# A change to a kernel

A Trainium2 kernel in Tile. Each change is traced through the code before it is run; then its result is given, and at the end why.

## The inputs

From the reference program:

~~~python
D_MODEL = 1024
BATCH = 1
SEQ = 256
DEPTH = 1
CHUNK = 64
Q_BLOCK = 128
EPS = 1e-6
ROPE_THETA = 10000.0
DA_HEADS = 4
DA_HEAD_DIM = 64
DA_V_DIM = 2 * DA_HEAD_DIM
DA_QK_WIDTH = DA_HEADS * 2 * DA_HEAD_DIM
DA_WIDTH = DA_HEADS * DA_V_DIM
HG_HEADS = 4
HG_KEY_DIM = 128
HG_V_DIM = 128
HG_WIDTH = HG_HEADS * HG_KEY_DIM
N_BRANCHES = 2
IN_SPLITS = [DA_QK_WIDTH, DA_QK_WIDTH, DA_WIDTH,
             HG_WIDTH, HG_WIDTH, HG_HEADS * HG_V_DIM, HG_HEADS * HG_V_DIM,
             D_MODEL, D_MODEL]
IN_COLS = sum(IN_SPLITS)
N_EXPERTS = 32
TOP_K = 4
D_EXPERT = D_MODEL
SWIGLU_LIMIT = 7.0
SWIGLU_ALPHA = 1.702
MOE_BLOCK = 256
kernel_name = "hybrid_diffattn_hgrn2_moe_block"
_drawn_inputs = setup_inputs
def setup_inputs(seed: int = 0) -> dict:
    key = jax.random.key(seed)
    ks = jax.random.split(key, 32)
    nrm = lambda k, shape, s: jax.random.normal(k, shape, jnp.float32) * s
    gain = lambda k, shape: 1.0 + 0.05 * jax.random.normal(k, shape, jnp.float32)
    L, D, E = DEPTH, D_MODEL, N_EXPERTS
    return {
        "x": nrm(ks[0], (BATCH, SEQ, D), 1.0),
        "c": nrm(ks[1], (BATCH, D), 1.0),
        "w_mod": nrm(ks[2], (L, D, 6 * D), 0.5 * D ** -0.5),
        "b_mod": nrm(ks[3], (L, 6 * D), 0.02),
        "norm_pre_mix": gain(ks[4], (L, D)),
        "norm_post_mix": gain(ks[5], (L, D)),
        "w_in": nrm(ks[6], (L, D, IN_COLS), D ** -0.5),
        "da_lambda_q1": nrm(ks[7], (L, DA_HEAD_DIM), 0.1),
        "da_lambda_k1": nrm(ks[8], (L, DA_HEAD_DIM), 0.1),
        "da_lambda_q2": nrm(ks[9], (L, DA_HEAD_DIM), 0.1),
        "da_lambda_k2": nrm(ks[10], (L, DA_HEAD_DIM), 0.1),
        "da_subln": gain(ks[11], (L, DA_V_DIM)),
        "hg_lb_logits": nrm(ks[12], (L + 1, HG_WIDTH), 0.1),
        "hg_norm": gain(ks[13], (L, HG_V_DIM)),
        "w_branch_a": nrm(ks[14], (L, DA_WIDTH, D), DA_WIDTH ** -0.5),
        "w_branch_b": nrm(ks[15], (L, HG_HEADS * HG_V_DIM, D), (HG_HEADS * HG_V_DIM) ** -0.5),
        "w_out": nrm(ks[16], (L, D, D), D ** -0.5),
        "norm_pre_ffn": gain(ks[17], (L, D)),
        "norm_post_ffn": gain(ks[18], (L, D)),
        "router_w": nrm(ks[19], (L, D, E), D ** -0.5),
        "router_b": nrm(ks[20], (L, E), 0.01),
        "w_gate_up": nrm(ks[21], (L, E, D, 2 * D_EXPERT), D ** -0.5),
        "b_gate_up": nrm(ks[22], (L, E, 2 * D_EXPERT), 0.02),
        "w_down": nrm(ks[23], (L, E, D_EXPERT, D), D_EXPERT ** -0.5),
        "b_down": nrm(ks[24], (L, E, D), 0.02),
    }
def setup_inputs(seed=0):
    import zlib
    import numpy as np
    out = dict(_drawn_inputs(seed))
    spreads = {}
    factors = {'da_lambda_q1': 2.699,
     'da_lambda_k1': 3.796,
     'da_lambda_q2': 8.0,
     'da_lambda_k2': 7.882,
     'hg_lb_logits': 5.893,
     'norm_post_ffn': 3.997,
     'router_b': 3.634,
     'b_gate_up': 8.0,
     'b_down': 8.0}
    for name, (base, spread) in spreads.items():
        noise = np.random.default_rng([zlib.crc32(name.encode()), seed]).standard_normal(out[name].shape)
        drawn = base * np.exp(spread * noise) if base else spread * noise
        out[name] = __import__('jax').numpy.asarray(drawn.astype(out[name].dtype))
    for name, factor in factors.items():
        out[name] = (out[name] * factor).astype(out[name].dtype)
    return out
~~~

## The kernel

This version passes the check below. Parts that the changes do not touch are left out, as marked.

~~~python
import math
from collections import deque
from contextlib import ExitStack, nullcontext
import numpy as np
import concourse.bass as bass
import concourse.tile as tile
from concourse import mybir
from concourse.masks import make_identity
from concourse._compat import with_exitstack
F32 = mybir.dt.float32
F32R = mybir.dt.float32r
BF16 = mybir.dt.bfloat16
I32 = mybir.dt.int32
AF = mybir.ActivationFunctionType
ALU = mybir.AluOpType
AX = mybir.AxisListType
ET = mybir.EngineType
PSUM = bass.MemoryType.PSUM
P = 128
D = 1024
S = 256
KD = D // P
NT = S // P
NE = 32
TOPK = 4
DFF = 1024
H = 4
EPS = 1e-6
LIMIT = 7.0
# ... lines 30 to 40 stand in the diff
LASTS = 27
NEG = float(np.finfo(np.float32).min)
@with_exitstack
def kernel_body(ctx, tc, a, out):
    nc = tc.nc
    const = ctx.enter_context(tc.tile_pool(name="const", bufs=1, side="left"))
    arena = ctx.enter_context(tc.tile_pool(name="arena", bufs=1, side="left"))
    small = ctx.enter_context(tc.tile_pool(name="small", bufs=4, side="left"))
    lctx = ExitStack()
    late = lctx.enter_context(tc.tile_pool(name="late", bufs=1, side="right"))
    psa = ctx.enter_context(tc.tile_pool(name="psa", bufs=4, space=PSUM))
    psb = ctx.enter_context(tc.tile_pool(name="psb", bufs=2, space=PSUM))
    psc = ctx.enter_context(tc.tile_pool(name="psc", bufs=2, space=PSUM))
    def bank(pool, *shape):
        t = pool.tile([P, 512], F32, name="bank")
        if not shape:
            return t
        if len(shape) == 2:
            return t[:, : shape[0] * shape[1]].rearrange("p (a b) -> p a b", b=shape[1])
        return t[:, : shape[0]]
    piece = lambda i, dt=F32: (arena if i < NA else mo).tile([P, 2048], dt, name="piece", tag=f"ar{i}", bufs=1)
    held = {}
    def ar(i):
        if i not in held:
            held[i] = piece(i)
        return held[i]
    slots = deque()
    def use(*pieces):
        slots.clear()
        slots.extend(pieces)
    def chunk(src, *shape):
        v = part(spot(), 0, *shape)
        nc.sync.dma_start(v, src)
        return v
    def spot():
        slots.rotate(-1)
        return piece(slots[-1])
    def part(t, off, *shape):
        t = ar(t) if isinstance(t, int) else t
        v = t[:, off : off + int(np.prod(shape))]
        if len(shape) == 2:
            return v.rearrange("p (a b) -> p a b", b=shape[1])
        if len(shape) == 3:
            return v.rearrange("p (a b c) -> p a b c", b=shape[1], c=shape[2])
        return v
# ... lines 86 to 92 left out
    def split(v, n, m, order=False):
        hi = late.tile([P, 2048], F32R, name="hi", bufs=3).rearrange("p (a b) -> p a b", b=m)
        (seq if order else now)(A, lambda: nc.scalar.copy(hi, v))
# ... lines 96 to 99 left out
    def split_between(v, m, before):
        hi = late.tile([P, 2048], F32R, name="hi", bufs=3).rearrange("p (a b) -> p a b", b=m)
        lo = piece(parts[0], F32R).rearrange("p (a b) -> p a b", b=m)
        parts.rotate(-1)
        for i in range(2):
            before(i)
            h = slice(2 * i, 2 * i + 2)
            seq(A, lambda: nc.scalar.copy(hi[:, h], v[:, h]))
            seq(V, lambda: nc.vector.tensor_tensor(lo[:, h], v[:, h], hi[:, h].bitcast(F32), ALU.subtract))
        return hi, lo
    def mm3(out, lhs, rhs, start, stop):
        (ah, al), (bh, bl) = lhs, rhs
        nc.tensor.matmul(out, ah, bh, start=start, stop=False, skip_group_check=True)
        nc.tensor.matmul(out, ah, bl, start=False, stop=False, skip_group_check=True)
        return nc.tensor.matmul(out, al, bh, start=False, stop=stop, skip_group_check=True)
    rows = lambda ap, r0, n: ap[r0 : r0 + n * P, :].rearrange("(k p) n -> p k n", p=P)
    as_rows = lambda ap: ap.rearrange("(r q) -> r q", q=P)
    one_row = lambda ap: ap.rearrange("(o q) -> o q", o=1)
    x = const.tile([P, NT, D], F32, name="x")
# ... lines 119 to 124 left out
    vec_rows += [(8 * i, 8 * i + 8, n) for i, n in enumerate(("norm_pre_mix", "norm_pre_ffn", "norm_post_mix", "norm_post_ffn"))]
    def mod_loads(h, between=()):
        ws, between = [], list(between)
        for i in range(KD // 2):
            w = part(piece(slots.popleft()), 0, 2, 2, 512)
            for m in range(2):
                nc.sync.dma_start(w[:, m], rows(a["w_mod"], 2 * P * i, 2)[:, :, 512 * (2 * m + h) : 512 * (2 * m + h + 1)])
# ... lines 132 to 138 left out
    ident = const.tile([P, P], F32, name="ident")
    make_identity(nc, ident)
# ... lines 141 to 145 left out
    nc.gpsimd.affine_select(out=lower, in_=ones, pattern=[[1, P]], compare_op=ALU.is_gt, fill=0.0,
                            base=0, channel_multiplier=-1)
    iota = const.tile([P, S + CA], F32, name="iota")
    nc.gpsimd.iota(iota, pattern=[[1, S + CA]], base=1, channel_multiplier=0, allow_small_or_imprecise_dtypes=True)
    xn2 = const.tile([P, NT, D], F32, name="xn2")
    acc = const.tile([P, NT, D], F32, name="acc")
    gw2 = const.tile([P, KD], F32, name="gw2")
    s2 = late.tile([P, D], F32, name="s2")
    bgu = const.tile([96, 2 * DFF], BF16, name="bgu")
    sel = const.tile([96, NE], BF16, name="sel")
# ... lines 156 to 159 left out
    posm = const.tile([P, NT, NE], F32, name="posm")
    gates = const.tile([P, NT, NE], F32, name="gates")
    counts = const.tile([1, NE + 1], I32, name="counts")
    homes = {"s0": (0, 0), "s1": (0, 1024), "s3": (1, 0), "s7": (1, 1024), "s4": (7, 0), "s8": (7, 1024),
             "s2": (s2, 0), "sx0": (xn2[:, 0], 0), "sx1": (xn2[:, 1], 0), "s5": (acc[:, 0], 0), "s6": (acc[:, 1], 0)}
    home = lambda n, *shape: part(*homes[n], *shape)
    t4 = lambda n: home(n, H, S)
    turn = {}
    def rot(n, *shape):
        t, off, size, bufs = {"t0": (4, 0, 512, 2), "t1": (4, 1024, 512, 2), "t2": (5, 0, 512, 2), "at": (5, 1024, 256, 2)}[n]
        turn[n] = (turn.get(n, -1) + 1) % bufs
        return part(t, off + size * turn[n], *shape)
    def rstd_of(ss, n, dim):
        v = small.tile([P, 8], F32, name="rs_v")[:, :n]
        r = small.tile([P, 8], F32, name="rs_r")[:, :n]
        nc.vector.tensor_scalar(v, ss, 1.0 / dim, EPS, ALU.mult, ALU.add)
        nc.gpsimd.tensor_tensor(r, v, mhalf[:, :n], ALU.pow)
        return r
    def square_mean(junk, v, ms):
        return nc.scalar.activation(junk, v, AF.Square, scale=D**-0.5, accum_out=ms)
    def rstd_of_halves(ms, order=False):
        v = small.tile([P, 1], F32, name="rh_v")
        r = small.tile([P, 1], F32, name="rh_r")
        (seq if order else now)(V, lambda: nc.vector.scalar_tensor_tensor(v, ms[:, 0:1], EPS, ms[:, 1:2], ALU.add, ALU.add))
        nc.gpsimd.tensor_tensor(r, v, mhalf[:, 0:1], ALU.pow)
        return r
    pt = bank(psb, KD)
    nc.tensor.transpose(pt, crow, ident[0:KD, 0:KD])
    csil = late.tile([P, KD], F32, name="csil")
    first = nc.scalar.activation(csil, pt, AF.Sigmoid)
    nc.vector.tensor_tensor(csil, pt, csil, ALU.mult)
    csx = late.tile([P, KD, 32], F32, name="csx")
    nc.vector.tensor_copy(csx, csil.unsqueeze(2).to_broadcast([P, KD, 32]))
    ssx = late.tile([P, NT], F32, name="ssx")
    with tc.issue_after(first.ins):
        for t in range(NT):
            nc.scalar.activation(part(2, t * D, D), x[:, t], AF.Square, accum_out=ssx[:, t : t + 1])
    rx = rstd_of(ssx, NT, D)
# ... lines 198 to 200 left out
    def mod_part(pm, i, w):
        for j in range(4):
            last = nc.tensor.matmul(pm[32 * j : 32 * j + 32], csx[:, 2 * i + j % 2], w[:, j // 2, j % 2], start=i == 0, stop=i == KD // 2 - 1)
        return last
    def mod_half(h, pm):
        m = late.tile([P, 512], F32, name="modrow")
        seq(A, lambda: nc.scalar.copy(m, pm))
        ptm = bank(psb, 4, P)
        for i in range(4):
            seq(T, lambda: nc.tensor.transpose(ptm[:, i], m[:, i * P : (i + 1) * P], ident))
        src = ptm.rearrange("p i (m k r) -> p k m i r", m=2, k=2)[..., 0]
        of_half = lambda v: v.rearrange("p (m k) -> p m k", m=2)[:, :, 4 * h : 4 * h + 4]
        seq(V, lambda: nc.vector.tensor_tensor(of_half(modc[:, 0:16]), src[:, 0], of_half(b_sh1_sc1), ALU.add))
        seq(V, lambda: nc.vector.tensor_tensor(of_half(modc[:, 0:16]), of_half(modc[:, 0:16]), src[:, 1], ALU.add))
        ks = slice(4 * h, 4 * h + 4)
        seq(V, lambda: nc.vector.scalar_tensor_tensor(sa1[:, ks], sc1[:, ks], 1.0, npm[:, ks], ALU.add, ALU.mult))
    def transposed_cols(src, kp, pool):
        ph = bank(pool, 2, S)
        for k in range(2):
            for t in range(NT):
                nc.tensor.transpose(ph[:, k, t * P : (t + 1) * P], src[:, t, (2 * kp + k) * P : (2 * kp + k + 1) * P], ident)
        return ph
    hTh, hTl = (part(piece(i, F32R), 0, KD, S) for i in (14, 15))
    def normed(kp, ph, engine):
        f = late.tile([P, 512], F32, name="f", bufs=2).rearrange("p (k s) -> p k s", k=2)
        for i in range(2):
            ki = slice(2 * kp + i, 2 * kp + i + 1)
            if engine is A:
                seq(A, lambda: nc.scalar.activation(f[:, i], ph[:, i], AF.Identity, bias=sh1[:, ki], scale=sa1[:, ki]))
            else:
                seq(V, lambda: nc.vector.tensor_scalar(f[:, i], ph[:, i], sa1[:, ki], sh1[:, ki], ALU.mult, ALU.add))
        return f
    def normed_split(kp, f):
        ks = slice(2 * kp, 2 * kp + 2)
        seq(A, lambda: nc.scalar.copy(hTh[:, ks], f))
        seq(V, lambda: nc.vector.tensor_tensor(hTl[:, ks], f, hTh[:, ks].bitcast(F32), ALU.subtract))
    def win_chunk(i, kh):
        return chunk(rows(a["w_in"], 512 * kh, 4)[:, :, 512 * i : 512 * (i + 1)], 4, 512)
# ... lines 239 to 242 left out
    def proj(w):
        pp = [bank(psa) for t in range(NT)]
        for kh, (wh, wl) in enumerate(w):
            for t in range(NT):
                ts = slice(t * P, (t + 1) * P)
                for k in range(4):
                    K = 4 * kh + k
                    mm3(pp[t], (hTh[:, K, ts], hTl[:, K, ts]), (wh[:, k], wl[:, k]), K == 0, K == KD - 1)
        return pp
    def proj_T(pp, kh, w, hs=range(H), ks=range(4)):
        wh, wl = w
        for h in hs:
            hs = slice(h * P, (h + 1) * P)
            for k in ks:
                K = 4 * kh + k
                last = mm3(pp[h // 2][:, h % 2], (wh[:, k, hs], wl[:, k, hs]), (hTh[:, K], hTl[:, K]), K == 0 and h % 2 == 0, K == KD - 1)
        return last
    pm = bank(psb)
    for i, w in enumerate(mods[:3]):
        seq(T, lambda: mod_part(pm, i, w))
    pt = bank(psb, P)
    seq(T, lambda: nc.tensor.transpose(pt, vec, ident))
    seq(V, lambda: nc.vector.tensor_copy(cols, pt))
# ... lines 266 to 278 left out
    seq(V, lambda: nc.vector.tensor_tensor(lb, lbe[:, 0], lbe[:, 1], ALU.add))
    seq(V, lambda: nc.vector.reciprocal(lb, lb))
    seq(V, lambda: nc.vector.tensor_tensor(lb, lb, lbe[:, 0], ALU.mult))
    seq(V, lambda: nc.vector.tensor_scalar(olb, lb, -1.0, 1.0, ALU.mult, ALU.add))
    seq(T, lambda: mod_part(pm, 3, mods[3]))
    ph = [transposed_cols(xn2, kp, psc) for kp in (0, 1)]
    mod_half(0, pm)
    f = [normed(kp, ph[kp], V) for kp in (0, 1)]
    pf, pq = ([bank(psa, 2, S) for hp in range(2)] for i in range(2))
    use(8, 9, 10)
    wf = split_between(win_chunk(4, 0), 512, lambda kp: normed_split(kp, f[kp]))
# ... lines 290 to 296 left out
    ph = [transposed_cols(xn2, kp, psc) for kp in (2, 3)]
    pm = bank(psb)
# ... lines 299 to 308 left out
    f = [normed(kp, ph[kp - 2], e) for kp, e in ((2, A), (3, V))]
# ... lines 310 to 312 left out
    for i, n in enumerate(("da_lambda_q1", "da_lambda_q2", "da_lambda_k1", "da_lambda_k2")):
# ... lines 314 to 329 left out
    def vec_sum(c0, rest):
# ... lines 331 to 339 left out
        def last():
            if rest is gate1:
                return gate1(ga)
            pc = bank(psb, KD)
# ... lines 344 to 363 left out
    def gate1(ga):
        for n in range(2):
            ns = slice(512 * n, 512 * (n + 1))
            nc.vector.tensor_tensor(ga[32 * n : 32 * n + 1, ns], ga[32 * n : 32 * n + 1, ns], brow[32 * n : 32 * n + 1], ALU.add)
            pg = bank(psb)
# ... lines 369 to 376 left out
        for _ in range(min(n, len(side))):
            side.popleft()()
    def roped(w, dst):
        pp = proj(w)
        for t in range(NT):
            t1, t2 = rot("t0", 8, 2, 32), rot("t1", 8, 2, 32)
            p4 = pp[t].rearrange("p (g z r) -> p g z r", g=8, z=2)
            cs = rope[:, 0, t].rearrange("p (z r) -> p z r", z=2)
# ... lines 385 to 450 left out
    for t, pp in enumerate(proj(w)):
# ... lines 452 to 481 left out
    for t, pp in enumerate(proj(win(2))):
# ... lines 483 to 485 left out
    for b in range(NT):
# ... lines 487 to 509 left out
        for h in range(H):
            nc.vector.scalar_tensor_tensor(ab[:, h], pb[:, h, 1], cf[:, h : h + 1], pb[:, h, 0], ALU.mult, ALU.add)
        an.append(ab)
        den.append(ri)
    def head_rstd(src):
        sq5 = rot("t1", 512)
        ss = small.tile([P, H], F32, name="ssb")
        nc.scalar.activation(sq5, src.rearrange("p h v -> p (h v)"), AF.Square)
        nc.vector.tensor_reduce(ss, sq5.rearrange("p (h v) -> p h v", h=H), AX.X, ALU.add)
        return rstd_of(ss, H, P)
    sg = home("s2", NT, 512)
    for t, pg in enumerate(proj(win(6))):
        nc.scalar.activation(sg[:, t], pg, AF.Sigmoid)
        nc.vector.tensor_tensor(sg[:, t], pg, sg[:, t], ALU.mult)
    aside(2)
    yb = home("s4", NT, 512)
    for t in range(NT):
        po = bank(psc, H, P)
        for h in range(H):
            hs = slice(h * P, (h + 1) * P)
            nc.tensor.matmul(po[:, h], AT[:, t, h], vi[:, t, hs], start=True, stop=False, skip_group_check=True)
            for n in range(2 * t, 2 * t + 2):
                if n:
                    r0 = (n % 2) * CH
                    nc.tensor.matmul(po[r0 : r0 + CH, h], qt[:, h, n * CH : (n + 1) * CH], St[:, n - 1, h], start=False, stop=True, skip_group_check=True)
        r = head_rstd(po)
        for h in range(H):
            hs = slice(h * P, (h + 1) * P)
            nc.vector.scalar_tensor_tensor(yb[:, t, hs], po[:, h], r[:, h : h + 1], sg[:, t, hs], ALU.mult, ALU.mult)
    siga, sigb = xn2, acc
    def gate(i, dst, n):
        for t, pp in enumerate(proj(win(i))):
            nc.scalar.activation(dst[:, t, 512 * n : 512 * (n + 1)], pp, AF.Sigmoid)
    gate(7, siga, 0)
    aside(3)
    ya = home("s0", NT, 512)
    for b in range(NT):
        po = bank(psc, H, P)
        for h in range(H):
            pat = bank(psb, b + 1, P)
            for s in range(b + 1):
                nc.tensor.transpose(pat[:, s], an[b][:, h, s * P : (s + 1) * P], ident)
            at = rot("at", b + 1, P)
            nc.scalar.copy(at, pat)
            for s in range(b + 1):
                nc.tensor.matmul(po[:, h], at[:, s], va[:, s, h * P : (h + 1) * P], start=s == 0, stop=s == b)
        oo = rot("t0", H, P)
        for h in range(H):
            nc.vector.tensor_scalar(oo[:, h], po[:, h], den[b][:, h, 0:1], None, ALU.mult)
# ... lines 559 to 561 left out
    def transposed_y(src, i, scale):
        dst = piece(i, F32R)
        dh, dl = part(dst, 0, H, S), part(dst, 1024, H, S)
        for t in range(NT):
            ts = slice(t * P, (t + 1) * P)
            pr = bank((psb, psc)[t], H, P)
            for h in range(H):
                nc.tensor.transpose(pr[:, h], src[:, t, h * P : (h + 1) * P], ident)
            f = late.tile([P, 512], F32, name="f", bufs=2).rearrange("p (h s) -> p h s", h=H)
            nc.scalar.activation(f, pr, AF.Copy, scale=scale)
            nc.scalar.copy(dh[:, :, ts], f)
# ... lines 573 to 578 left out
    for i, t in enumerate((3, 5, 2)):
        slots.insert(2 + i, t)
    gate(9, sigb, 0)
    yT.append(transposed_y(ya, 6, subs))
    for i, t in enumerate((4, 0)):
        slots.insert(4 + i, t)
# ... lines 585 to 587 left out
    for n in range(2):
        ns = slice(512 * n, 512 * (n + 1))
        wb, wa = [split(chunk(rows(a[w], 0, 4)[:, :, ns], 4, 512), 4, 512) for w in ("w_branch_b", "w_branch_a")]
        for t in range(NT):
            ts = slice(t * P, (t + 1) * P)
            for (wh, wl), (yh, yl), sig in ((wb, yT[0], sigb), (wa, yT[1], siga)):
                pp = bank(psa)
                for h in range(H):
                    last = mm3(pp, (yh[:, h, ts], yl[:, h, ts]), (wh[:, h], wl[:, h]), h == 0, h == H - 1)
                nc.vector.tensor_tensor(sig[:, t, ns], pp, sig[:, t, ns], ALU.mult)
            nc.vector.tensor_tensor(siga[:, t, ns], siga[:, t, ns], sigb[:, t, ns], ALU.add)
        if n == 0:
            with tc.issue_after(last.ins):
                side.popleft()()
    mg = siga
    slots.insert(2, 1)
    slots.insert(3, 6)
    mTh, mTl = hTh, hTl
    for kp in range(KD // 2):
        ph = transposed_cols(mg, kp, psa)
        ks = slice(2 * kp, 2 * kp + 2)
        nc.scalar.copy(mTh[:, ks], ph)
        nc.vector.tensor_tensor(mTl[:, ks], ph, mTh[:, ks].bitcast(F32), ALU.subtract)
    py = [[bank(psa) for n in range(2)] for t in range(NT)]
    junk = lambda: late.tile([P, 512], BF16, name="junk", bufs=2)
    my = late.tile([P, NT, 2], F32, name="my")
    mx = late.tile([P, NT, 2], F32, name="mx")
    def w_out_half(n):
        ns = slice(512 * n, 512 * (n + 1))
        wo = [split(chunk(rows(a["w_out"], 512 * kh, 4)[:, :, ns], 4, 512), 4, 512) for kh in range(2)]
        def times(t, ks):
            ts = slice(t * P, (t + 1) * P)
            for K in ks:
                wh, wl = wo[K // 4]
                last = mm3(py[t][n], (mTh[:, K, ts], mTl[:, K, ts]), (wh[:, K % 4], wl[:, K % 4]), K == 0, K == KD - 1)
            return last
        return times
    def square(t, n):
        return square_mean(junk(), py[t][n], my[:, t, n : n + 1])
    def gated(t, n):
        return nc.vector.tensor_tensor(py[t][n], py[t][n], gw1[:, 512 * n : 512 * (n + 1)], ALU.mult)
    rwm = late.tile([P, KD, NE], F32, name="rwm")
    lg, top = const.tile([P, NT, NE], F32, name="lg"), const.tile([P, NT, 8], F32, name="top")
    mask = const.tile([P, NT, NE], F32, name="mask")
    hT2 = [acc[:, t].rearrange("p (k s) -> p k s", k=KD) for t in range(NT)]
    def router_weights():
        nc.vector.tensor_tensor(rwm, rw, sa2.unsqueeze(2).to_broadcast([P, KD, NE]), ALU.mult)
        pl = bank(psb, NE)
        for k in range(KD):
            nc.tensor.matmul(pl, sh2[:, k : k + 1].to_broadcast([P, P]), rw[:, k], start=k == 0, stop=k == KD - 1)
        nc.vector.tensor_tensor(rb, pl, rb, ALU.add)
    def residual(t, n, r):
        ns = slice(512 * n, 512 * (n + 1))
        seq(V, lambda: nc.vector.scalar_tensor_tensor(x[:, t, ns], py[t][n], r, x[:, t, ns], ALU.mult, ALU.add))
        seq(A, lambda: square_mean(junk(), x[:, t, ns], mx[:, t, n : n + 1]))
    def rstd(ms):
        r = small.tile([P, 1], F32, name="rh_r")
        v = small.tile([P, 1], F32, name="rh_v")
        seq(V, lambda: nc.vector.scalar_tensor_tensor(v, ms[:, 0:1], EPS, ms[:, 1:2], ALU.add, ALU.add))
        nc.gpsimd.tensor_tensor(r, v, mhalf[:, 0:1], ALU.pow)
        return r
    def transposed_x(t, n):
        ph = bank(psc, 4, P)
        for k in range(4):
            seq(T, lambda: nc.tensor.transpose(ph[:, k], x[:, t, (4 * n + k) * P : (4 * n + k + 1) * P], ident))
        return ph
    def logits(t, between=lambda k: None):
        pl = bank(psb, NE)
# ... lines 656 to 659 left out
    def largest(t, pl, r2):
        seq(V, lambda: nc.vector.scalar_tensor_tensor(lg[:, t], pl, r2, rb, ALU.mult, ALU.add))
        seq(V, lambda: nc.vector.max(top[:, t], lg[:, t]))
        seq(V, lambda: nc.vector.memset(top[:, t, TOPK:8], BIG))
        rep = late.tile([P, NE], F32, name="rep", bufs=2)
        seq(V, lambda: nc.vector.match_replace(rep, top[:, t], lg[:, t], -BIG))
        seq(V, lambda: nc.vector.tensor_tensor(mask[:, t], rep, lg[:, t], ALU.not_equal))
    def slots_of(t):
        pr = bank(psb, NE)
# ... lines 669 to 687 left out
    seq(A, lambda: nc.scalar.copy(hT2[0][:, 0:4], ph[0]))
# ... lines 689 to 699 left out
    seq(A, lambda: nc.scalar.copy(hT2[1][:, 4:8], ph[1]))
    r21 = rstd(mx[:, 1])
    largest(0, pl0, r20)
    for t, r2 in enumerate((r20, r21)):
# ... lines 704 to 706 left out
    put = lambda t, pr: seq(V, lambda: nc.vector.scalar_tensor_tensor(posm[:, t], pr, 1.0, mask[:, t], ALU.add, ALU.mult))
# ... lines 708 to 710 left out
    prc = bank(psb, NE)
    for t in range(NT):
        seq(T, lambda: nc.tensor.matmul(prc, ones, mask[:, t], start=t == 0, stop=t == NT - 1))
    def count():
        seq(V, lambda: nc.vector.tensor_copy(counts[:, 0:NE], prc[0:1]))
        seq(V, lambda: nc.vector.tensor_reduce(counts[:, NE : NE + 1], prc[0:1], AX.X, ALU.max))
    def softmax():
        for t in range(NT):
            nv = small.tile([P, 1], F32, name="nv")
            nc.vector.tensor_scalar(nv, top[:, t, 0:1], -1.0, None, ALU.mult)
            ex = small.tile([P, NE], F32, name="ex", bufs=2)
            nc.scalar.activation(ex, lg[:, t], AF.Exp, bias=nv)
            nc.vector.tensor_tensor(ex, ex, mask[:, t], ALU.mult)
            gs = small.tile([P, 1], F32, name="gs")
            nc.vector.tensor_reduce(gs, ex, AX.X, ALU.add)
            nc.vector.reciprocal(gs, gs)
            nc.vector.tensor_scalar(gates[:, t], ex, gs, None, ALU.mult)
    for i, t in enumerate((14, 15, 11, 12, 13, 7)):
        slots.insert(2 + i, t)
    lctx.close()
    mo = ctx.enter_context(tc.tile_pool(name="mo", bufs=2, side="right", reuse_waits="tile"))
    for i in range(NM):
        slots.insert(8 + i, NA + i)
    nc.gpsimd.memset(acc, 0.0)
    def down_bias():
        p = spot()[0:NE]
        bdn, gT = part(p, 0, D), part(p, D, S)
        nc.sync.dma_start(bdn, a["b_down"])
        def turn():
            pg = bank(psc, S)
            for t in range(NT):
                last = nc.tensor.transpose(pg[0:NE, t * P : (t + 1) * P], gates[:, t], ident)
            nc.scalar.copy(gT, pg[0:NE])
            return last
        def add(t, n):
            ns = slice(512 * n, 512 * (n + 1))
            pc = bank(psc)
            last = nc.tensor.matmul(pc, gT[:, t * P : (t + 1) * P], bdn[:, ns], start=True, stop=True)
            nc.vector.tensor_tensor(acc[:, t, ns], acc[:, t, ns], pc, ALU.add)
            return last
        return [turn] + [lambda t=t, n=n: add(t, n) for t in range(NT) for n in range(2)]
    def slot_is(oh, t, e0, ne, s0, n):
        return nc.vector.tensor_tensor(oh, iota[:, None, s0 : s0 + n].to_broadcast([P, ne, n]),
                                       posm[:, t, e0 : e0 + ne].unsqueeze(2).to_broadcast([P, ne, n]), ALU.is_equal)
    def onehot(e0, ne, s0, n):
        oh = mo.tile([P, NT, EB, CA], F32, name="oh")
        oh = oh.rearrange("p t e c -> p t (e c)")[:, :, : ne * n].rearrange("p t (e c) -> p t e c", c=n)
        for t in range(NT):
            slot_is(oh[:, t], t, e0, ne, s0, n)
        return oh.rearrange("p t e c -> p t (e c)")
    def gathered(ph, xg, kp, cs):
        k = 2 * kp
        nc.scalar.activation(xg[:, k, cs], ph[:, 0], AF.Identity, bias=sh2[:, k : k + 1], scale=sa2[:, k : k + 1])
        nc.vector.tensor_scalar(xg[:, k + 1, cs], ph[:, 1], sa2[:, k + 1 : k + 2], sh2[:, k + 1 : k + 2], ALU.mult, ALU.add)
    def gather(oh, xg, kp, c0=0, c1=None, pool=psc):
        cs = slice(c0, c1 or oh.shape[2])
        ph = bank(pool, 2, cs.stop - c0)
        for j in range(2):
            k = 2 * kp + j
            for t in range(NT):
                last = nc.tensor.matmul(ph[:, j], xn2[:, t, k * P : (k + 1) * P], oh[:, t, cs], start=t == 0, stop=t == NT - 1)
        gathered(ph, xg, kp, cs)
        return last
    def gather_batch(e0):
        xg = mo.tile([P, KD, EB * CA], F32, name="xg")
        oh = onehot(e0, EB, 0, CA)
        return xg, [lambda kp=kp: gather(oh, xg, kp) for kp in range(KD // 2)]
    def swiglu(g, u, s):
        nc.vector.tensor_scalar(g, g, LIMIT, None, ALU.min)
        nc.scalar.activation(s, g, AF.Sigmoid, scale=ALPHA)
        nc.vector.tensor_scalar(u, u, LIMIT, -LIMIT, ALU.min, ALU.max)
        nc.vector.tensor_tensor(s, g, s, ALU.mult)
        nc.vector.scalar_tensor_tensor(s, u, 1.0, s, ALU.add, ALU.mult)
# ... lines 784 to 885 stand in the diff
        for kp in range(KD // 2):
            gather(oh, xr, kp, pool=psb)
        wg = [chunk(rows(a["w_gate_up"][e], P * k, 1), 1, 2 * DFF) for k in range(KD)]
        wd = [chunk(rows(a["w_down"][e], 2 * P * i, 2), 2, D) for i in range(4)]
        p = spot()
        at, gt, s = part(p, 0, 2, 4, P), part(p, 2 * 4 * P, S), part(p, 2 * 4 * P + S, 512)
        for h in range(2):
            for i in range(2):
                ns = slice(1024 * i + 512 * h, 1024 * i + 512 * h + 512)
                nc.tensor.matmul(pp[i], sel[:, e : e + 1].to_broadcast([96, P]), bgu[:, ns], start=True, stop=False)
# ... lines 896 to 905 stand in the diff
        for n in range(2):
            ns = slice(512 * n, 512 * (n + 1))
            py = bank(psb)
            for kk in range(KD):
                nc.tensor.matmul(py, at[:, kk // 4, kk % 4], wd[kk // 2][:, kk % 2, ns], start=kk == 0, stop=kk == KD - 1)
            nc.scalar.copy(s, py)
            for t in range(NT):
                nc.tensor.matmul(fin[t][n], gt[:, t * P : (t + 1) * P], s, start=False, stop=True, skip_group_check=True)
    def rare(fin, spare):
        for _ in range(4):
            slots.pop()
        engines = [ET.PE, ET.Activation, ET.DVE, ET.SP]
        with tc.If(nc.values_load(counts[0:1, NE : NE + 1], engines=engines, min_val=0, max_val=S) > CA):
            for e in range(NE):
                cnt = nc.values_load(counts[0:1, e : e + 1], engines=engines, min_val=0, max_val=S)
                with tc.If(cnt > CA):
                    rest_of(e, CA, fin, spare)
                    with tc.If(cnt > CA + P):
                        rest_of(e, CA + P, fin, spare)
    xg = mo.tile([P, KD, EB * CA], F32, name="xg")
    oh = mo.tile([P, NT, EB, CA], F32, name="oh")
    for t in range(NT):
        seq(V, lambda: slot_is(oh[:, t], t, 0, EB, 0, CA))
    count()
    oh = oh.rearrange("p t e c -> p t (e c)")
    ph = [bank((psc, psb)[kp % 2], 2, CA) for kp in range(KD // 2)]
    for t in range(NT):
        for k in range(KD):
            seq(T, lambda: nc.tensor.matmul(ph[k // 2][:, k % 2], xn2[:, t, k * P : (k + 1) * P], oh[:, t, 0:CA], start=t == k % 2 == 0,
                                            stop=t == NT - 1, skip_group_check=True))
    for kp in range(KD // 2):
# ... lines 937 to 997 stand in the diff
        for n in range(2):
            square_mean(sq, fin[t][n], ss[:, n : n + 1])
            seq(V, lambda: nc.vector.tensor_tensor(acc[:, t, 512 * n : 512 * (n + 1)], fin[t][n], w2[:, n], ALU.mult))
            yield
        yield rstd_of_halves(ss, True)
    def finish(t, n, r):
        ns = slice(512 * n, 512 * (n + 1))
        seq(V, lambda: nc.vector.scalar_tensor_tensor(x[:, t, ns], acc[:, t, ns], r, x[:, t, ns], ALU.mult, ALU.add))
        nc.sync.dma_start(out[t * P : (t + 1) * P, ns], x[:, t, ns])
    m0, m1 = mean(0), mean(1)
    next(m0), next(m0)
    r0 = next(m0)
    next(m1)
    finish(0, 0, r0)
    next(m1)
    r1 = next(m1)
    finish(0, 1, r0)
    finish(1, 0, r1)
    finish(1, 1, r1)
def _rope_tables():
    pos = np.arange(S, dtype=np.float32)
    inv = np.float32(10000.0) ** (-np.arange(0, 64, 2, dtype=np.float32) / np.float32(64))
    ang = (pos[:, None] * inv[None, :].astype(np.float32)).astype(np.float32)
    cos, sin = np.cos(ang).astype(np.float32), np.sin(ang).astype(np.float32)
    return np.concatenate([cos, cos], axis=1), np.concatenate([-sin, sin], axis=1)
_SHAPES = {
    "x": (S, D), "c": (D,), "w_mod": (D, 6 * D), "b_mod": (6 * D,), "norm_pre_mix": (D,), "norm_post_mix": (D,),
    "w_in": (D, 5632), "da_lambda_q1": (64,), "da_lambda_k1": (64,), "da_lambda_q2": (64,), "da_lambda_k2": (64,),
    "da_subln": (128,), "hg_lb_logits": (D,), "hg_norm": (128,), "w_branch_a": (512, D), "w_branch_b": (512, D),
    "w_out": (D, D), "norm_pre_ffn": (D,), "norm_post_ffn": (D,), "router_w": (D, NE), "router_b": (NE,),
    "w_gate_up": (NE, D, 2 * DFF), "b_gate_up": (NE, 2 * DFF), "w_down": (NE, DFF, D), "b_down": (NE, D),
}
def kernel(**inputs):
    import concourse.bacc as _bacc
    import concourse.tile as _tile
    from concourse.bass_utils import run_bass_kernel_spmd as _run
    nc = _bacc.Bacc("TRN2", target_bir_lowering=False, num_devices=1)
    arrays, args = {}, {}
    host = {n: np.ascontiguousarray(inputs[n]).reshape(s) for n, s in _SHAPES.items()}
    host["rope_cos"], host["rope_sin"] = _rope_tables()
# ... lines 1038 to 1040 left out
    out = nc.dram_tensor("out_0_dram", (S, D), F32, kind="ExternalOutput").ap()
# ... lines 1042 to 1044 left out
    return r.results[0]["out_0_dram"].reshape(1, S, D)
~~~

## The check

Each version is built for the chip and then run in the instruction-level simulator with its race detector on. The run must end, and the outputs must be finite and agree with the reference within bounds. A version can fail by a data race, a semaphore race, a deadlock, NaN or inf, wrong values, a read of memory that it has not written, or a refusal by the build. The simulator fills memory that was never written with NaN and refuses most reads of bytes that still belong to an earlier tile. Tile gives a tile its slot at its first write; tiles of one tag take their slots in the order in which the code first writes them, while other ready work may be reordered; a deadlock over slots is found when the kernel is built. The race detector takes semaphore waits and drains, with what follows from them, as order. Queue order serves between TensorE's matmuls and transposes, except in the row-tile case below; on another engine it does not order a compute instruction's write after an earlier compute instruction's read, whatever the distance. It also counts as data races, when nothing orders them, two engines on one PSUM bank and 32-partition quadrant, reads included; two matmuls from different row tiles of one tiling mode into one bank and quadrant; and two Pool instructions in which different Q7 cores both read or both write the same 16 partitions, the cores being counted from each operand's start partition. A wait on an engine's compute instruction covers its earlier compute instructions. Most reads of SBUF or PSUM bytes last written under another tensor's name are refused, padding included.

## Change 1, to the kernel above

~~~diff
--- before.py
+++ after.py
@@ -30,11 +30,10 @@
 ALPHA = 1.702
 LAMBDA_INIT = 0.8 - 0.6 * math.exp(0.0)
 CH = 64
+C = 64
+CA = 96
 U = 32
-CA = 96
-KI = (4, 8)
 EB = 2
-GB = 4
 BIG = 3.0e38
 NA = 16
 NM = 2
@@ -784,102 +783,84 @@
         return s
     quarter = lambda v, q: v.rearrange("p (h q c) -> p h q c", h=2, q=4)[:, :, q]
     halves = lambda v: v.rearrange("p (h c) -> p h c", h=2)
-    def gate_up(e, xg, wg, cnt):
-        pp = [bank(psa) for _ in range(CA // U)]
-        def bias(u):
+    def bias(e, out, m, of):
+        nc.tensor.matmul(out, sel[:, e : e + 1].to_broadcast([96, m]), of, start=True, stop=False, skip_group_check=True)
+    def gate_up_64(e, pg, pu, xg, wg, ks):
+        places = [(pg, 0), (pg, C), (pu, 0), (pu, C)]
+        if ks[0] == 0:
+            for q, (pp, r) in enumerate(places):
+                bias(e, pp[r : r + C], C, bgu[:, 512 * q : 512 * (q + 1)])
+        for k in ks:
+            for q, (pp, r) in enumerate(places):
+                nc.tensor.matmul(pp[r : r + C], xg[:, k, :C], wg[k][:, 0, 512 * q : 512 * (q + 1)],
+                                 start=False, stop=k == KD - 1, skip_group_check=True)
+    def gate_up_32(e, po, xg, wg, ks, s0):
+        if ks[0] == 0:
             for q in range(4):
-                nc.tensor.matmul(halves(pp[u][U * q : U * q + U]), sel[:, e : e + 1].to_broadcast([96, U]), quarter(bgu, q),
-                                 start=True, stop=False, skip_group_check=True)
-        def some(u, ks):
-            for k in ks:
-                for q in range(4):
-                    last = nc.tensor.matmul(halves(pp[u][U * q : U * q + U]), xg[:, k, U * u : U * u + U], quarter(wg[k][:, 0], q),
-                                            start=False, stop=k == KD - 1, skip_group_check=True)
-            return last
-        bias(0)
-        ki = KI[e > 0]
-        for kp in range(KD // ki):
-            ks = range(ki * kp, ki * kp + ki)
-            last = some(0, ks)
-            with tc.If(cnt > U):
-                if kp == 0:
-                    bias(1)
-                some(1, ks)
-                with tc.If(cnt > 2 * U):
-                    if kp == 0:
-                        bias(2)
-                    some(2, ks)
-        return pp
+                bias(e, halves(po[U * q : U * q + U]), U, quarter(bgu, q))
+        for k in ks:
+            for q in range(4):
+                nc.tensor.matmul(halves(po[U * q : U * q + U]), xg[:, k, s0 : s0 + U], quarter(wg[k][:, 0], q),
+                                 start=False, stop=k == KD - 1, skip_group_check=True)
     def transposed(act, at, n, pt=None):
-        pt = bank(psb, n, P) if pt is None else pt[:, : n * P].rearrange("p (a b) -> p a b", b=P)
+        pt = bank(psb, n, P) if pt is None else pt
         for j in range(n):
-            last = nc.tensor.transpose(pt[:, j], act[:, j * P : (j + 1) * P], ident)
-        nc.scalar.copy(at, pt)
-        return last
-    def down(at, wd):
-        py = bank(psb)
+            nc.tensor.transpose(pt[:, j], act[:, j * P : (j + 1) * P], ident)
+        for h in range(2):
+            (nc.vector.tensor_copy if h else nc.scalar.copy)(at[:, h * n // 2 : (h + 1) * n // 2], pt[:, h * n // 2 : (h + 1) * n // 2])
+    def down_64(at, wd, py):
+        for kk in range(KD):
+            half, j = divmod(kk, 4)
+            for n in range(2):
+                nc.tensor.matmul(py[C * n : C * n + C], at[:, j, C * half : C * half + C], wd[kk // 2][:, kk % 2, 512 * n : 512 * (n + 1)],
+                                 start=kk == 0, stop=kk == KD - 1, skip_group_check=True)
+    def down_32(at, wd, py):
         for kk in range(KD):
             q, j = divmod(kk, 2)
             for c in range(4):
                 nc.tensor.matmul(py[U * c : U * c + U, 0:256], at[:, j, U * q : U * q + U], wd[kk // 2][:, kk % 2, 256 * c : 256 * (c + 1)],
                                  start=kk == 0, stop=kk == KD - 1, skip_group_check=True)
-        return py
-    def placed(py, y, r):
-        for c in range(4):
-            dst, src = y[U * r : U * r + U, 256 * c : 256 * (c + 1)], py[U * c : U * c + U, 0:256]
-            nc.vector.tensor_copy(dst, src) if c % 2 else nc.scalar.copy(dst, src)
     def weigh(gd, i, t, s0):
         nc.vector.tensor_scalar(gd, iota[:, None, s0 : s0 + gd.shape[2]].to_broadcast(list(gd.shape)), posm[:, t, i : i + 1], gates[:, t, i : i + 1],
                                 ALU.is_equal, ALU.mult)
-    def weighted_group(e, gt):
-        gd = mo.tile([P, NT, GB, U], F32, name="gd", bufs=1)
+    def weights(e, gd, s0, n):
         for t in range(NT):
-            slot_is(gd[:, t], t, e, GB, 0, U)
-            nc.vector.tensor_tensor(gd[:, t], gd[:, t], gates[:, t, e : e + GB].unsqueeze(2).to_broadcast([P, GB, U]), ALU.mult)
-        def turn():
-            pt = bank(psc, NT, P)
+            weigh(gd[:, t].rearrange("p (z c) -> p z c", c=n), e, t, s0)
+    def turned(gd, gt, pt):
+        for t in range(NT):
+            nc.tensor.transpose(pt[:, t * P : (t + 1) * P], gd[:, t], ident)
+        nc.scalar.copy(gt, pt[:, :S])
+    def combine(gt, y, n):
+        for c in range(4):
+            pc = bank((psc, psb)[c // 2], NT, 256)
+            cs = slice(256 * c, 256 * (c + 1))
+            if n == U:
+                rs, src = slice(U * c, U * c + U), y[U * c : U * c + U, 0:256]
+            else:
+                h = c // 2
+                rs, src = slice(C * h, C * h + C), y[C * h : C * h + C, 256 * (c % 2) : 256 * (c % 2) + 256]
             for t in range(NT):
-                last = nc.tensor.transpose(pt[:, t], gd[:, t].rearrange("p z c -> p (z c)"), ident)
-            nc.scalar.copy(gt, pt.rearrange("p t s -> p (t s)"))
-            return last
-        return turn
-    def combine_group(gt, y):
-        def part(t, n):
-            ns = slice(512 * n, 512 * (n + 1))
-            pc = bank(psc)
-            last = nc.tensor.matmul(pc, gt[:, t * P : (t + 1) * P], y[:, ns], start=True, stop=True)
-            nc.vector.tensor_tensor(acc[:, t, ns], acc[:, t, ns], pc, ALU.add)
-            return last
-        return [lambda t=t, n=n: part(t, n) for t in range(NT) for n in range(2)]
-    def more_sum(gto, py):
-        yo = mo.tile([P, 256], F32, name="yo", tag="gdo", bufs=1)
-        nc.scalar.copy(yo, py[:, 0:256])
-        for c in range(4):
-            pc = bank((psc, psb)[c % 2], NT, 256)
-            for t in range(NT):
-                nc.tensor.matmul(pc[:, t], gto[32 * c : 32 * c + 32, t * P : (t + 1) * P], yo[32 * c : 32 * c + 32], start=True, stop=True)
-            cs = slice(256 * c, 256 * (c + 1))
+                nc.tensor.matmul(pc[:, t], gt[rs, t * P : (t + 1) * P], src, start=True, stop=True)
             nc.vector.tensor_tensor(acc[:, :, cs], acc[:, :, cs], pc, ALU.add)
-    def more_sum_into(fin, gto, py):
-        yo = mo.tile([P, KD, EB * CA], F32, name="xg").rearrange("p k c -> p (k c)")[:, :D]
-        nc.vector.memset(yo, 0.0)
-        for c in range(4):
-            nc.scalar.copy(yo[32 * c : 32 * c + 32, 256 * c : 256 * (c + 1)], py[32 * c : 32 * c + 32, 0:256])
+    def combine_into(fin, gt, y, n):
         for t in range(NT):
-            for n in range(2):
-                nc.tensor.matmul(fin[t][n], gto[:, t * P : (t + 1) * P], yo[:, 512 * n : 512 * (n + 1)], start=False, stop=True,
-                                 skip_group_check=True)
-    def more(e, u, so, wd, fin=None, pt=None):
-        ato, gto = mo.tile([P, 2, P], F32, name="ato", bufs=1), mo.tile([P, S], F32, name="gto", bufs=1)
-        transposed(so, ato, 2)
-        gdo = mo.tile([P, NT, 4, U], F32, name="gdo", bufs=1)
-        pt = bank(psc, S) if pt is None else pt[:, :S]
-        for t in range(NT):
-            weigh(gdo[:, t], e, t, U * u)
-            nc.tensor.transpose(pt[:, t * P : (t + 1) * P], gdo[:, t].rearrange("p z c -> p (z c)"), ident)
-        nc.scalar.copy(gto, pt)
-        py = down(ato, wd)
-        more_sum(gto, py) if fin is None else more_sum_into(fin, gto, py)
+            for h in range(2):
+                if n == C:
+                    nc.tensor.matmul(fin[t][h], gt[C * h : C * h + C, t * P : (t + 1) * P], y[C * h : C * h + C], start=False, stop=True,
+                                     skip_group_check=True)
+                else:
+                    for c in (2 * h, 2 * h + 1):
+                        cs = slice(256 * (c % 2), 256 * (c % 2) + 256)
+                        nc.tensor.matmul(fin[t][h][:, cs], gt[U * c : U * c + U, t * P : (t + 1) * P], y[U * c : U * c + U, 0:256],
+                                         start=False, stop=True, skip_group_check=True)
+    def out_of(at, wd, n, y, gd, gt, fin, pt):
+        py = bank(psb)
+        turned(gd, gt, bank(psc) if pt is None else pt)
+        (down_64 if n == C else down_32)(at, wd, py)
+        w = 512 if n == C else 256
+        nc.scalar.copy(y[:, : w // 2], py[:, : w // 2])
+        nc.vector.tensor_copy(y[:, w // 2 : w], py[:, w // 2 : w])
+        combine(gt, y, n) if fin is None else combine_into(fin, gt, y, n)
     def rest_of(e, s0, fin, pp):
         xr = mo.tile([P, KD, EB * CA], F32, name="xg")
         oh = onehot(e, 1, s0, P)
@@ -896,10 +877,10 @@
                 for k in range(KD):
                     nc.tensor.matmul(pp[i], xr[:, k, :P], wg[k][:, 0, ns], start=False, stop=k == KD - 1)
             transposed(swiglu(*pp, s), at[:, h], 4)
-        gd = mo.tile([P, NT, GB, U], F32, name="gd", bufs=1)
+        gd = mo.tile([P, 512], F32, name="y", bufs=1)
         pt = bank(psb, S)
         for t in range(NT):
-            gv = gd[:, t].rearrange("p z c -> p (z c)")
+            gv = gd[:, t * P : (t + 1) * P]
             weigh(gv.unsqueeze(1), e, t, s0)
             nc.tensor.transpose(pt[:, t * P : (t + 1) * P], gv, ident)
         nc.scalar.copy(gt, pt)
@@ -937,61 +918,68 @@
         gathered(ph[kp], xg, kp, slice(0, CA))
     first = [lambda kp=kp: gather(oh, xg, kp, CA) for kp in range(KD // 2)]
     softmax()
-    pend = None
+    load = lambda e: nc.values_load(counts[0:1, e : e + 1], engines=[ET.PE, ET.Activation, ET.DVE], min_val=0, max_val=S)
+    fin = pt = None
     for e in range(NE):
-        r = e % GB
-        cnt = nc.values_load(counts[0:1, e : e + 1], engines=[ET.PE, ET.Activation, ET.DVE], min_val=0, max_val=S)
+        j = e % EB
+        cnt = load(e)
         wg = [chunk(rows(a["w_gate_up"][e], P * k, 1), 1, 2 * DFF) for k in range(KD)]
         if e == LASTS:
             w2 = part(piece(slots.popleft()), 0, 2, 512)
             for n, pr in enumerate(rows_of(gw2, psc)):
                 nc.scalar.copy(w2[:, n], pr)
-        pp = gate_up(e, xg[:, :, e % EB * CA : (e % EB + 1) * CA], wg, cnt)
-        act = swiglu(pp[0][:, 0:256], pp[0][:, 256:512], mo.tile([P, 256], F32, name="s", bufs=1))
-        fill = []
-        if r == 0:
-            fill = combine_group(*pend) if pend is not None else []
-            gt = mo.tile([P, S], F32, name="gt", bufs=1)
-            fill.insert(2, weighted_group(e, gt))
-            y = mo.tile([P, D], F32, name="y", bufs=1)
-        if e == 0:
-            fill += first
-        if e % EB == 0:
+        if j == 0:
             xgn, todo = gather_batch(e + EB) if e + EB < NE else (None, [])
-            fill += todo[:1]
+            fill = (first if e == 0 else []) + todo[:2]
         elif e < NE - 1:
-            fill += todo[1:] + (down_bias() if e == LASTS else [])
-        else:
+            fill = todo[2:] + (down_bias() if e == LASTS else [])
+        xe = xg[:, :, j * CA : (j + 1) * CA]
+        pg, pu, po = bank(psa), bank(psa), bank(psa)
+        act = mo.tile([P, 512], F32, name="s", bufs=1)
+        so = mo.tile([P, 256], F32, name="so", bufs=1)
+        gd = mo.tile([P, NT, P], F32, name="gd", bufs=1)
+        gdo = mo.tile([P, NT, P], F32, name="gdo", bufs=1)
+        for ks in (range(4), range(4, KD)):
+            with tc.If(cnt > U) as many:
+                gate_up_64(e, pg, pu, xe, wg, ks)
+                with tc.If(cnt > C):
+                    gate_up_32(e, po, xe, wg, ks, C)
+                if ks[0]:
+                    swiglu(pg, pu, act)
+                    weights(e, gd, 0, C)
+                    with tc.If(cnt > C):
+                        swiglu(po[:, :256], po[:, 256:], so)
+                        weights(e, gdo, C, U)
+            with many.Else():
+                gate_up_32(e, pg, xe, wg, ks, 0)
+                if ks[0]:
+                    swiglu(pg[:, :256], pg[:, 256:], act[:, :256])
+                    weights(e, gd, 0, U)
+        if e == NE - 1:
             fin = [[bank(psc), bank(psc)], [bank(psa), bank(psa)]]
             def before(t, n):
                 return nc.tensor.matmul(fin[t][n], ident, acc[:, t, 512 * n : 512 * (n + 1)], start=True, stop=False, skip_group_check=True)
             fill = [lambda t=t, n=n: before(t, n) for t in range(NT) for n in range(2)]
-        at = mo.tile([P, 2, P], F32, name="actT", bufs=1)
-        so = mo.tile([P, 2, 256], F32, name="so", bufs=1)
-        wd = [chunk(rows(a["w_down"][e], 2 * P * i, 2), 2, D) for i in range(4)]
         for g in fill:
             g()
-        transposed(act, at, 2)
-        with tc.If(cnt > U):
-            swiglu(pp[1][:, 0:256], pp[1][:, 256:512], so[:, 0])
-            with tc.If(cnt > 2 * U):
-                swiglu(pp[2][:, 0:256], pp[2][:, 256:512], so[:, 1])
+        wd = [chunk(rows(a["w_down"][e], 2 * P * i, 2), 2, D) for i in range(4)]
         if e == NE - 1:
             spare = [bank(psa), bank(psa)]
             rare(fin, spare)
-        placed(down(at, wd), y, r)
-        with tc.If(cnt > U):
-            ends = (fin, spare[0]) if e == NE - 1 else ()
-            more(e, 1, so[:, 0], wd, *ends)
-            with tc.If(cnt > 2 * U):
-                more(e, 2, so[:, 1], wd, *ends)
-        if e % EB == EB - 1:
+            pt = spare[0]
+        at = mo.tile([P, 4, P], F32, name="actT", bufs=1)
+        y, gt = mo.tile([P, 512], F32, name="y", bufs=1), mo.tile([P, S], F32, name="gt", bufs=1)
+        with tc.If(cnt > U) as many:
+            transposed(act, at, 4)
+            out_of(at, wd, C, y, gd, gt, fin, pt)
+            with tc.If(cnt > C):
+                transposed(so, at[:, 0:2], 2)
+                out_of(at[:, 0:2], wd, U, y, gdo, gt, fin, pt)
+        with many.Else():
+            transposed(act[:, :256], at[:, 0:2], 2)
+            out_of(at[:, 0:2], wd, U, y, gd, gt, fin, pt)
+        if j == EB - 1:
             xg = xgn
-        if r == GB - 1:
-            pend = (gt, y)
-    for t in range(NT):
-        for n in range(2):
-            nc.tensor.matmul(fin[t][n], gt[:, t * P : (t + 1) * P], y[:, 512 * n : 512 * (n + 1)], start=False, stop=True, skip_group_check=True)
     def mean(t):
         sq = mo.tile([P, 512], BF16, name="fsq", tag="oh")
         ss = small.tile([P, 2], F32, name="fss")
~~~

### Trace

1. The diff, hunk by hunk.
- Hunk 1: adds `C = 64`, moves `CA = 96`, drops `KI` and `GB`.
- Hunk 2: `gate_up` becomes `gate_up_64` (banks `pg`, `pu`, 64-partition halves) and `gate_up_32` (one bank, four quadrants). `transposed` evacuates one PSUM tile in two halves, on ScalarE and VectorE. `down` becomes `down_64`/`down_32`. New `weights`, `turned`, `combine`, `combine_into` (accumulates into `fin`) and `out_of`.
- Hunk 3: in `rest_of`, `gd` becomes a `[P, 512]` tile under tag `y`.
- Hunk 4: expert loop rewritten with `If`/`Else` on `cnt > U`; three `psa` banks per expert; tags `s`, `so`, `gd`, `gdo`, `actT`, `y`, `gt` with `bufs=1`; the final group matmuls into `fin` are removed.

2. Leftover names. `GB` was used in the old `gd`, `weighted_group` and the loop, all removed; `KI` only in `gate_up`. `rest_of` still calls `transposed(swiglu(*pp, s), at[:, h], 4)` with `pt` None, and `at[:, h]` is `[P, 4, P]`: halves 0:2 and 2:4 are valid. `fill` is unset in the branch for e = 31, but `if e == NE - 1` assigns it before `for g in fill`. Every name that the change adds resolves in the printed lines.

3. `gate_up_64` layout. q = 0..3 maps to `pg[0:64]`, `pg[64:128]`, `pu[0:64]`, `pu[64:128]` with columns 0:512, 512:1024, 1024:1536, 1536:2048. Gate half h and up half h sit on the same partitions, as `swiglu(pg, pu, act)` needs. Does the second `bias` with `start=True` clear the first group's bits? The Trainium skill, "PSUM — Partial Sum Buffer", says the zero region is the bank times the quadrants written. `pg[0:64]` covers quadrants 0-1 and `pg[64:128]` quadrants 2-3: disjoint. All operands start at partition 0 with K = 96 or 128, so no two row tiles are involved.

4. `down_64`. `act` holds slot s, feature 512h + c at partition 64h + s. After the transposes, `at[:, j, 64*half : 64*half+64]` is feature block 512·half + 128j. kk = 0: half 0, j 0, rows 0:128; kk = 5: half 1, j 1, rows 640:768 = `wd[2][:, 1]`; kk = 7: rows 896:1024. These agree. `start=kk == 0` for n = 0, 1 lands on different quadrant pairs. `down_32` is the old body.

5. Two engines on one bank: `nc.scalar.copy(y[:, : w // 2], py...)` beside `nc.vector.tensor_copy(y[:, w // 2 : w], py...)`, and likewise in `transposed`. Both read one PSUM tile on all 128 partitions. Tile tracks bank overlap within a tensor and serializes a same-bank pair of different engines, so a wait is generated between them; this costs time only.

6. Written before read. For cnt ≤ 32, `act[:, :256]` is written and only that is transposed; `y[:, 0:256]` is written and `combine` with n = U reads `0:256`. `weights(e, gd, 0, U)` fills `gd[:, t]` as z = 4 copies of 32 slots, all 128 columns; with C, z = 2. `so` and `gdo` are written and read under the same `cnt > C`. How Tile treats a tile first written in either arm of an `If`, or in neither, is decided outside the printed lines.

7. `combine` row tiles, experts 0..30. `pc = bank((psc, psb)[c // 2], NT, 256)`: c = 0, 1 take two `psc` tiles, c = 2, 3 two `psb` tiles. With n = U the row starts are 0, 32, 64, 96; with n = C they are 0, 0, 64, 64. Each c has its own PSUM tile, and both t matmuls into it use the same `rs`. A reused slot waits for the release of its earlier tile, which follows a VectorE or ScalarE read. The `start=True` of t = 1 clears bits only; t = 0 is already complete and is read afterwards by the add. No conflict arises here.

8. Slots at e = 31. `psa` (4): `pg`, `pu`, `po`, then `fin[1][0]`, `fin[1][1]`, then two `spare`. The first three are released after the `swiglu` blocks, leaving two `fin` and two `spare` live: 4. `psc` (2) is held by `fin[0]`; `out_of` uses `pt = spare[0]` there and `combine_into` allocates nothing. `psb` serves the transposed tile and `py`: 2. `rest_of` takes tag `y` before the expert's own `y` is first written, and expert 30's `y` is already released. The counts fit.

9. `turned(gd, gt, pt)` at e = 31: `spare[0]` is the full `[P, 512]` tile, `pt[:, 0:128]` and `pt[:, 128:256]` are written, `pt[:, :S]` is read. Valid.

10. `combine_into`, n = C: `fin[t][h]` receives one matmul from rows 64h:64h+64; h = 0 and h = 1 go to different banks. The earlier `before` matmul is full-array, another tiling mode, and it set all bits, so `start=False` accumulates. This arm is clean by itself.

11. `combine_into`, n = U. For t = 0, h = 0: c = 0 writes `fin[0][0][:, 0:256]` from `gt[0:32, 0:128]` and `y[0:32, 0:256]`; c = 1 writes `fin[0][0][:, 256:512]` from `gt[32:64, ...]` and `y[32:64, ...]`. Both have K = 32 and M = 128, so the same tiling mode, row tiles 0 and 32, and both outputs cover all four quadrants of one bank. For h = 1: rows 64 and 96 into `fin[0][1]`. The same repeats for t = 1. Is anything ordering c = 0 before c = 1? They are adjacent on TensorE. Both inputs `gt` and `y` are complete before c = 0, so c = 1 carries no new wait that could cover c = 0. Tile gives two TensorE instructions queue order only, which does not serve across row tiles. The Trainium skill, "PSUM — Partial Sum Buffer", states that different row tiles may not access one bank at once and that software must synchronise them. The removed `more_sum_into` avoided this with a zeroed block-diagonal `yo` and K = 128. This is a race whenever the lines run.

12. Do the lines of step 11 run? They run for expert 31 when cnt ≤ 32 (`Else`) or cnt > 64 (inner `If`); for 33..64 only the arm of step 10 runs. The mean count is 256·4/32 = 32. `router_b` has spread about 0.036, small against logits of order 1, but the shift `sh2` adds a per-expert offset through `router_weights` of a few tenths, and column norms vary, so counts spread widely and skew right. The median lies at or slightly under 32, so cnt ≤ 32 is somewhat more likely than not, and cnt > 64 adds a few percent. The actual count cannot be computed from the printed lines.

13. Space. New tags: `s` +1 KiB, `so` −1 KiB, `actT` +1 KiB, `y` −2 KiB, and `ato`, `gto` are gone: a net decrease per partition.

14. Weighing. No build refusal, slot deadlock or wrong index shows in the printed lines. The one fault found is the pair of 32-row-tile matmuls into one `fin` bank, certain on every schedule once expert 31 takes the 32-slot path, which seems a little more likely than the 33..64 range. If the count falls in 33..64 the version would probably pass, unless tiles first written inside `If` arms trouble the build. The forecast is a data race at `combine_into`.

Verdict before the run: it fails with a data race (chance of passing: 33 in 100).

### Result

The version failed with a data race.

~~~text
PsumBankConflict: PSUM bank conflict (core 0): PE WRITE(bank_13559) and the earlier PE WRITE(bank_13559) both use PSUM bank 7, partitions 0-31, and nothing orders them: the earlier instruction is PE instruction #4136 and engine PE is only synchronized with PE instructions through #4135. PSUM collision: two Tensor Engine matmuls from different row tiles (stationary operands at SBUF partitions 0 and 32, tiling mode 32x128) write the same PSUM bank quadrant (partitions 0-127 and 0-127) without ordering. The PE array runs different row tiles of one tiling mode concurrently; on trn2 this is NRT error 1004 (PSUM_COLLISION) at 4 or more fp32 columns per matmul and silently wrong sums at 1-2 columns.
Prior Instruction I-23675 :  PE Matmult wait:S[DVE_49]>=2297 out=[dt.float32@bank_13559_set:[[512, 128], [1, 256]]] in=[dt.float32@y_23544_set:[[512, 32], [1, 256]], dt.float32@gt_23545_set:[[256, 32], [1, 128]]] start_tensor_calc=False stop_tensor_calc=True tile_size=(32, 128) tile_position=(0, 0) 
Current Instruction I-23676 :  PE Matmult out=[dt.float32@bank_13559_set+256:[[512, 128], [1, 256]]] in=[dt.float32@y_23544_set+16384:[[512, 32], [1, 256]], dt.float32@gt_23545_set+8192:[[256, 32], [1, 128]]] start_tensor_calc=False stop_tensor_calc=True tile_size=(32, 128) tile_position=(32, 0)  update:S[PE_49]+=2
~~~

## Trying a fix

Step 11 found this: I-23675 and I-23676 are `combine_into` with `n == U`, `c = 0` and `c = 1`, stationary rows 0 and 32 of `gt`, columns 0 and 256 of `bank_13559`. Each `fin` bank needs contributions from one row tile only.

~~~diff
--- before.py
+++ after.py
@@ -844,4 +844,9 @@
             nc.vector.tensor_tensor(acc[:, :, cs], acc[:, :, cs], pc, ALU.add)
     def combine_into(fin, gt, y, n):
+        if n == U:
+            yo = mo.tile([P, KD, EB * CA], F32, name="xg").rearrange("p k c -> p (k c)")[:, :D]
+            nc.vector.memset(yo, 0.0)
+            for c in range(4):
+                nc.scalar.copy(yo[U * c : U * c + U, 256 * c : 256 * (c + 1)], y[U * c : U * c + U, 0:256])
         for t in range(NT):
             for h in range(2):
@@ -850,8 +855,6 @@
                                      skip_group_check=True)
                 else:
-                    for c in (2 * h, 2 * h + 1):
-                        cs = slice(256 * (c % 2), 256 * (c % 2) + 256)
-                        nc.tensor.matmul(fin[t][h][:, cs], gt[U * c : U * c + U, t * P : (t + 1) * P], y[U * c : U * c + U, 0:256],
-                                         start=False, stop=True, skip_group_check=True)
+                    nc.tensor.matmul(fin[t][h], gt[:, t * P : (t + 1) * P], yo[:, 512 * h : 512 * (h + 1)], start=False, stop=True,
+                                     skip_group_check=True)
     def out_of(at, wd, n, y, gd, gt, fin, pt):
         py = bank(psb)
~~~

Each `fin` bank now gets one K = 128 matmul per 32-slot call. `yo` is zero outside its four blocks, so the four copies of the slots in `gt` give the same sums. It needs 1024 of the 1536 columns under tag `xg`, whose earlier tiles are finished by then, so space does not grow. The remaining risk is slot handling inside the `If` arms or a fault in the closing lines; the removed helper took the same kind of tile there. Chance of passing: 86 in 100.

The patched version passed the check.

The run confirms the cure for the outputs checked; the patched version was not run on a chip. "Each `fin` bank needs contributions from one row tile only" is too strict: a wait between the two matmuls would also serve. Given up are the 32-row matmuls into `fin`; added are a memset and a second copy of each block, since `py` still goes through `y`. The run does not show which 32-slot arm expert 31 took.

## Why change 1 failed

The Trainium skill, "PSUM — Partial Sum Buffer", gives the rule: different row tiles may not use one bank at once, disjoint columns included, and software must synchronise them. Before the change, the zeroed `yo` of `more_sum_into` and the closing matmuls from `y` used all 128 rows, so no row tiles met in `fin`. A chip would be harmed too: the page reports error 1004 at 4 or more fp32 columns.

The trace in hindsight. Step 11 decided it and holds. Step 13 recounts: `s` +1, `so` −1, `actT` +1, `y` −2, `ato` −1 and `gto` −1 KiB make −3 KiB per partition, a net decrease as it says. Step 12 rested on a guess about expert 31's count; the failing run shows that a 32-slot path was taken. Step 6's doubt is settled for the build: tiles first written inside `If` arms were accepted. The patched version passed, so no second fault showed behind the first.

To carry over. When a change introduces matmuls whose operands start at different partitions with fewer than 128 rows, accumulating or not, list the PSUM bank and quadrants that each one writes. Two row tiles of one tiling mode that write one bank and quadrant must be ordered, for example by a wait or an explicit drain, or the conflict must be removed, for example with separate banks or by merging them into one matmul over all the rows, even at disjoint columns.
